# A change to a kernel

A Trainium2 kernel in raw Bass. Each change is traced through the code before it is run; then its result is given, and at the end why.

## The inputs

From the reference program:

~~~python
D_MODEL = 1024
BATCH = 1
SEQ = 512
DEPTH = 1
DEC_BATCH = 8
DEC_SEQ = 4
PAST_LEN = 1024
PAGE_SIZE = 128
NSA_HEADS = 16
NSA_GROUPS = 4
NSA_HPG = NSA_HEADS // NSA_GROUPS
NSA_DK = D_MODEL // NSA_HEADS
CMP_BLOCK = 32
CMP_STRIDE = 16
CMP_HID = 4 * NSA_DK
SEL_BLOCK = 64
N_SEL = 16
WINDOW = 512
FORCE_BONUS = 1e4
N_KV_SLOTS = 4
DIFF_HEADS = 8
DIFF_DD = D_MODEL // (2 * DIFF_HEADS)
DIFF_DV = 2 * DIFF_DD
D_FF = 4 * D_MODEL
NUM_BUCKETS = 32
MAX_DISTANCE = 128
Q_BLOCK = 128
EPS = 1e-6
NEG_INF = -1e30
TINY = 1e-30
SPLIT_SIZES = (NSA_HEADS * NSA_DK, 6 * NSA_GROUPS * NSA_DK, 3 * NSA_HEADS,
               2 * DIFF_HEADS * DIFF_DD, 2 * DIFF_HEADS * DIFF_DD, DIFF_HEADS * DIFF_DV,
               D_MODEL, D_MODEL)
SPLIT_POINTS = tuple(int(v) for v in np.cumsum(SPLIT_SIZES)[:-1])
N_IN = int(sum(SPLIT_SIZES))
kernel_name = "nsa_diffattn_gated_hybrid_step"
~~~

## The kernel

This version passes the check below. Parts that the changes do not touch are left out, as marked.

~~~python
import math
from contextlib import ExitStack
import numpy as np
import concourse.bass as bass
from concourse import mybir
from concourse.alu_op_type import AluOpType as ALU
F32 = mybir.dt.float32
F32R = mybir.dt.float32r
I32 = mybir.dt.int32
ACT = mybir.ActivationFunctionType
AX = mybir.AxisListType
P = 128
D_MODEL = 1024
SEQ = 512
DEC_B, DEC_T = 8, 4
N_DEC = DEC_B * DEC_T
TOKENS = SEQ + N_DEC
PAST = 1024
PAGE = 128
N_PAGES = PAST // PAGE
HEADS, GROUPS, DK = 16, 4, 64
HPG = HEADS // GROUPS
KVW = GROUPS * DK
CMP_BLOCK, CMP_STRIDE, CMP_HID = 32, 16, 256
# ... lines 25 to 35 left out
KT = D_MODEL // P
QT = SEQ // P
TT = QT + 1
CW = 512
# ... lines 40 to 43 left out
class Chain:
    def __init__(self, eng, sem, base=0):
        self.eng, self.sem, self.base, self.n = eng, sem, base, 0
    def __call__(self, ins):
        self.n += 1
        ins.then_inc(self.sem, 1)
        self.eng.wait_ge(self.sem, self.base + self.n)
class Space:
    def __init__(self, nc, ctx, stage):
        self.nc, self.ctx, self.stage, self.sems = nc, ctx, stage, []
        ctx.callback(self.clear)
    def sb(self, name, shape, dt=F32):
        return self.ctx.enter_context(self.nc.sbuf_tensor(f"{self.stage}_{name}", shape, dt))
    def ctx_sb(self, ctx, name, shape, dt=F32):
        return ctx.enter_context(self.nc.sbuf_tensor(f"{self.stage}_{name}", shape, dt))
    def ps(self, name, shape):
        return self.ctx.enter_context(self.nc.psum_tensor(f"{self.stage}_{name}", shape, F32))
    def sem(self, name):
        self.sems.append(self.nc.alloc_semaphore(f"{self.stage}_{name}"))
        return self.sems[-1]
# ... lines 64 to 66 left out
class Shared:
    def __init__(self, nc, ctx):
        s = Space(nc, ctx, "all")
        self.space = s
# ... lines 71 to 76 stand in the diff
        self.h_in = [s.sem(f"h_in{u}") for u in range(HEADS_AT_ONCE)]
        self.lv_in, self.laid_ahead = s.sem("lv_in"), s.sem("laid_ahead")
        self.consts_in, self.q_in, self.kc_in = s.sem("consts_in"), s.sem("q_in"), s.sem("kc_in")
        self.sel_in = [s.sem(f"sel_in{k}") for k in range(N_PAGES)]
# ... lines 81 to 83 left out
    def weights(self, ctx):
        s, nc = self.space, self.space.nc
        self.first = s.ctx_sb(ctx, "first", [P, 2 * KT * CW])
# ... lines 87 to 92 stand in the diff
    def early(self, ctx):
        s = self.space
        self.lv = s.ctx_sb(ctx, "lv", [P, 4, DD])
        self.gain = s.ctx_sb(ctx, "gain", [P, DV])
class Ahead:
    def __init__(self, s, ctx):
        self.win = s.ctx_sb(ctx, "win", [P, 2, WINDOW // P, 2 * KVW])
        self.dk = [s.ctx_sb(ctx, f"dk{k}", [P, 2, DHEADS * P]) for k in range(KEYS_AHEAD)]
        queries = s.ctx_sb(ctx, "queries", [2 * 32, D_MODEL])
        self.qn, self.qd = queries[0:2 * DEC_T, :], queries[32:32 + 2 * DEC_T, :]
        self.kc = s.ctx_sb(ctx, "kc", [P, KVW])
        self.con = s.ctx_sb(ctx, "con", [P, C_ALL])
        self.selw = s.ctx_sb(ctx, "selw", [CMPS, N_SLC])
        self.b_nsa = s.ctx_sb(ctx, "b_nsa", [P, DECW])
        self.b_win = s.ctx_sb(ctx, "b_win", [P, WINDOW + DEC_T])
        self.b_dif = s.ctx_sb(ctx, "b_dif", [P, NCOL])
        self.lam = s.ctx_sb(ctx, "lam", [P, 4])
KEY_PAGES, KEYS_AHEAD = 4, 1
# ... lines 111 to 117 stand in the diff
        sp.dma_start(a.b_nsa[rows, :], d["decb"][0:HEADS].rearrange("h t k -> (h t) k")).then_inc(g.consts_in, 16)
        sp.dma_start(a.b_win[rows, :], d["decb"][0:HEADS, :, PAST - WINDOW:NCOL].rearrange("h t k -> (h t) k")
                     ).then_inc(g.consts_in, 16)
        for j in range(2):
            heads = slice(HEADS + 4 * j, HEADS + 4 * j + 4)
            for m in range(2):
                at = rows.start + 32 * j + 16 * m
                sp.dma_start(a.b_dif[at:at + 16, :], d["decb"][heads, :, 0:NCOL].rearrange("h t k -> (h t) k")
                             ).then_inc(g.consts_in, 16)
# ... lines 127 to 131 left out
def page_values(sp, d, g, i):
    return [[sp.value_load(g.table[0:1, (2 * i + b) * N_PAGES + k:(2 * i + b) * N_PAGES + k + 1],
                           min_val=0, max_val=d["cache_nsa"].shape[0] - 1) for k in range(N_PAGES)] for b in range(2)]
def sel_load(sp, d, g, pages, ks):
    sel = g.big[:].rearrange("p b (k e) -> p b k e", k=N_PAGES)
    for k in ks:
        for b in range(2):
            sp.dma_start(sel[:, b, k, :], d["cache_nsa"][bass.ds(pages[b][k], 1), :, 2 * KVW:4 * KVW]
# ... lines 140 to 144 left out
def key_load(sp, d, g, pages, i, k):
    n = (N_PAGES * i + k) % KEY_PAGES
    for b in range(2):
        sp.dma_start(g.ahead.dk[n][:, b, :], d["cache_diff"][bass.ds(pages[b][k], 1), :, 0:1024]
                     .rearrange("n p e -> (n p) e")).then_inc(g.dk_in[n], 16)
def prompt_rows(g):
    return g.big[:, 1, :].rearrange("p (t c) -> p t c", t=QT)
def closing_loads(sp, d, g):
    sp.dma_start(g.big[:, 0, :].rearrange("p (k c) -> p k c", k=KT),
# ... lines 154 to 171 stand in the diff
Q_D, K_D, V_D, GA, GB = 2608, 3632, 4656, 5680, 6704
CHUNKS = (
    [(Q_N + CW * j, "query", "q", CW * j) for j in range(2)]
# ... lines 175 to 182 left out
FIRST_PAGES = 3
def bias_rows(d):
    t = d["kc_s"]
    return bass.AP(tensor=t.tensor, offset=t.offset, ap=[[BROW, HEADS + DHEADS], [1, BROW]])
def bias_strips(d, first, n):
    t = d["kc_s"]
    return bass.AP(tensor=t.tensor, offset=t.offset + first * BROW + BTOP - 384, ap=[[BROW, n], [-1, P], [1, STRIP]])
def project(nc, d, shared):
    with ExitStack() as ctx:
        s = Space(nc, ctx, "pj")
        x = shared.first[:, 0:TT * D_MODEL].rearrange("p (t c) -> p t c", t=TT)
# ... lines 194 to 212 left out
        hot = shared.first[0:BUCKETS + 1, TT * D_MODEL:TT * D_MODEL + BROW]
        brow = s.sb("brow", [24, BROW])
        ps = s.ps("ps", [P, TT, CW])
        pt = s.ps("pt", [P, 2, CW])
        ssum_set = s.sem("ssum_set")
        gains_in, table_in, heads_in = s.sem("gains_in"), s.sem("table_in"), s.sem("heads_in")
        x_in = [s.sem(f"x_in{t}") for t in range(TT)]
        x_sq, x_rstd = s.sem("x_sq"), s.sem("x_rstd")
        x_turned, x_hi, x_ready = s.sem("x_turned"), s.sem("x_hi"), s.sem("x_ready")
        mask_row, bias_mm, bias_row, bias_out = s.sem("mask_row"), s.sem("bias_mm"), s.sem("bias_row"), s.sem("bias_out")
# ... lines 223 to 228 left out
        gates_mm, gates_laid = s.sem("gates_mm"), s.sem("gates_laid")
        tile_done = s.sem("tile_done")
        bank_free = [s.sem(f"bank_free{t}") for t in range(TT)]
# ... lines 232 to 238 stand in the diff
        ORDER = [*range(NC - 2), NC, NC - 2, NC - 1]
        at_place = {c: x for x, c in enumerate(ORDER)}
        units = [(c, t) for c in ORDER for t in (QT, *range(QT))]
        def dests(c, t):
            name, at = (CHUNKS[c][2], CHUNKS[c][3]) if c < NC else ("g", 0)
            k = (at_place[c] * TT + (t + 1) % TT) % 3
# ... lines 245 to 260 left out
        @block.sync
        def _(sp):
# ... lines 263 to 273 left out
            sp.dma_start(tab[0:BUCKETS, :], d["rel_bias_table"]).then_inc(table_in, 16)
            sp.dma_start(hot, d["bucket_hot"]).then_inc(table_in, 16)
            sp.dma_start(w[:, 1, :, :], w_view[:, :, CHUNKS[1][0]:CHUNKS[1][0] + CW]).then_inc(w_in[1], 16)
            for j, name in enumerate(("nsa_q_gain", "diff_q_gain", "diff_k_gain", "nsa_k_gain")):
# ... lines 278 to 283 stand in the diff
            sp.wait_ge(bias_row, 4)
# ... lines 285 to 301 stand in the diff
                        flat = d[f"cmp_pe_{name}"].rearrange("l e -> (l e)").rearrange("(q a h i) -> a h i q", a=4, h=2, i=32)
                        for a in range(4):
                            for h in range(2):
                                sp.dma_start(shared.pe_t[32 * a:32 * a + 32, c - FIRST_PAGES - 8, h:2 * KT:2], flat[a, h, :, :]
                                             ).then_inc(shared.small_in, 16)
                if t == QT and NC - 2 <= c < NC:
                    k = c - (NC - 2)
                    sp.wait_ge(tile_done, TT * at_place[c] + 1)
# ... lines 310 to 314 left out
                if t == QT and c + 2 < NC:
                    sp.wait_ge(tile_done, TT * at_place[c] + 1)
# ... lines 317 to 322 left out
                    sp.wait_ge(y_ready, n_normed)
                else:
                    sp.wait_ge(bank_free[t], at_place[c] + 2)
                for dst, src in dests(c, t):
                    sp.dma_start(dst, src).then_inc(stored[n % 3], 16)
            sp.wait_ge(bias_out, 16 * 3)
            for k in range(3):
                sp.wait_ge(stored[k], stores[k])
        @block.scalar
        def _(act):
            def square(t):
                act.wait_ge(x_in[t], 16 if t < QT else 64)
                if t:
                    act.wait_ge(x_sq, t)
                nc.scalar.activation(squares[:], x[:, t, :], ACT.Square, accum_out=ssum[:, t:t + 1]).then_inc(x_sq, 1)
            def high_parts(k):
                act.wait_ge(x_turned, k + 1)
# ... lines 340 to 346 left out
            for t in range(2, TT):
# ... lines 348 to 353 left out
            nc.scalar.activation(rstd[:], ssum[:], ACT.Sqrt).then_inc(x_sq, 1)
            def split(c):
                act.wait_ge(w_in[c % 2], 16 * (c // 2 + (1 if c % 2 else 0)))
                if c >= 2:
                    act.wait_ge(tile_done, TT * (at_place[c - 2] + 1))
# ... lines 359 to 361 left out
            for first, n in ((0, HEADS), (HEADS, DHEADS)):
                act.dma_start(d["toep"][first:first + n, :, :], bias_strips(d, first, n)).then_inc(bias_out, 16)
# ... lines 364 to 367 left out
            for n, (c, t) in enumerate(units):
# ... lines 369 to 371 left out
                if (c, t) == (NC - 1, QT):
                    act.wait_ge(tile_done, n + 1)
                    act.wait_ge(shared.w1_in[0], 16 * 8)
                    nc.scalar.activation(shared.hi[:, 1, :], shared.big[:, 1, :], ACT.Copy).then_inc(shared.w1_hi, 1)
                if kind in ("query", "key", "key_value"):
                    a, b = (rws, cols) if kind != "key_value" else ((P, KVW) if t < QT else (64, P))
                    act.wait_ge(tile_done, n + 1)
# ... lines 379 to 385 left out
                if kind == "gate":
                    act.wait_ge(tile_done, n + 1)
                    if n >= 3:
                        act.wait_ge(stored[n % 3], store_level[n - 3])
                    nc.scalar.activation(y[0:rws, n % 3, 0:cols], ps[0:rws, t, 0:cols],
# ... lines 391 to 396 stand in the diff
            for t in range(TT):
                nc.vector.nop().then_inc(bank_free[t], 1)
# ... lines 399 to 406 left out
            dve.wait_ge(x_turned, KT + 1)
# ... lines 408 to 411 left out
            for j in range(4):
                dve.wait_ge(bias_mm, j + 1)
                nc.vector.tensor_copy(brow[:, 389 * j:389 * (j + 1)], ps[0:24, j, 0:389]).then_inc(bias_row, 1)
            dve.wait_ge(x_sq, TT)
            nc.vector.tensor_scalar(ssum[:], ssum[:], 1.0 / D_MODEL, EPS, ALU.mult, ALU.add).then_inc(x_rstd, 1)
# ... lines 417 to 421 left out
            dve.wait_ge(x_sq, TT + 1)
# ... lines 423 to 437 left out
            for n, (c, t) in enumerate(units):
# ... lines 439 to 444 left out
                if (c, t) == (NC - 1, QT):
                    dve.wait_ge(shared.w1_hi, 1)
                    nc.vector.tensor_tensor(shared.lo[:, 1, :], shared.big[:, 1, :], shared.hi[:, 1, :].bitcast(F32),
                                            ALU.subtract).then_inc(shared.w1_lo, 1)
                if kind != "gate":
                    dve.wait_ge(tile_done, n + 1)
                    if n >= 3:
                        dve.wait_ge(stored[k], store_level[n - 3])
                if kind in ("query", "key", "key_value"):
# ... lines 454 to 457 left out
                    nc.vector.tensor_reduce(stat[0:a, m, 0, 0:g], sq[0:a, m, 0:b].rearrange("p (g e) -> p g e", e=DK),
                                            AX.X, ALU.add).then_inc(summed, 1)
                    dve.wait_ge(summed, 2 * n_sq + 1)
                    nc.vector.tensor_scalar(stat[0:a, m, 0, 0:g], stat[0:a, m, 0, 0:g], rsq[0:a, t:t + 1], EPS,
                                            ALU.mult, ALU.add).then_inc(summed, 1)
                    if kind == "key_value":
                        raw = (slice(0, P), slice(KVW, CW)) if t < QT else (slice(64, P), slice(0, P))
                        nc.vector.tensor_scalar(y[raw[0], k, raw[1]], ps[raw[0], t, raw[1]], rstd[raw[0], t:t + 1], None,
                                                ALU.mult).then_inc(dve_step, 1)
# ... lines 467 to 474 left out
                    dve.wait_ge(bank_free[t], at_place[c] + 2)
# ... lines 476 to 479 left out
                elif kind == "plain":
                    nc.vector.tensor_scalar(y[:, k, 0:cols], ps[:, t, 0:cols], rstd[:, t:t + 1], None,
# ... lines 482 to 488 stand in the diff
                                    ).then_inc(shared.laid_ahead, 1)
        @block.tensor
        def _(pe):
# ... lines 492 to 494 left out
            for k in range(KT):
# ... lines 496 to 499 left out
                ins.then_inc(x_turned, 1)
# ... lines 501 to 505 left out
            ins.then_inc(x_turned, 1)
            pe.wait_ge(table_in, 32)
            pe.wait_ge(mask_row, 1)
            for j in range(4):
                pe.matmul(ps[0:24, j, 0:389], tab[:], hot[:, 389 * j:389 * (j + 1)], start=True, stop=True).then_inc(bias_mm, 1)
            pe.wait_ge(x_ready, KT + 1)
            def chunk(place, hi, lo, raw, split_waits=()):
                pe.wait_ge(bank_free[QT], place + 1)
# ... lines 514 to 517 left out
                ins.then_inc(tile_done, 1)
                for sem, level in split_waits:
                    pe.wait_ge(sem, level)
                for t in range(QT):
                    pe.wait_ge(bank_free[t], place + 1)
# ... lines 523 to 527 left out
                    ins.then_inc(tile_done, 1)
            def full(u, place, split_waits=()):
# ... lines 530 to 570 left out
CHP = SEQ // CMP_STRIDE
JP = CMP_STRIDE // 2
CHUNKS_PER_PAGE = PAGE // CMP_STRIDE
PAGES_AT_ONCE = 2 * N_PAGES
GW = P + 2
def compress(nc, d, shared):
    with ExitStack() as ctx:
        s = Space(nc, ctx, "cm")
        raw = [x.rearrange("p (q e) -> p q e", q=CMP_STRIDE) for x in (shared.first[:], shared.big[:].rearrange("p u c -> p (u c)"))]
# ... lines 580 to 591 left out
        sq = s.sb("sq", [P, KVW])
        stat = s.sb("stat", [P, 3, GROUPS])
        out = s.sb("out", [P, 2, KVW])
        pt = s.ps("pt", [P, 2, CW])
        ph = s.ps("ph", [P, 4, CW])
        pc = s.ps("pc", [P, 2, CW])
# ... lines 598 to 604 stand in the diff
        squared, summed, rooted, step_sem, out_ready = (
            s.sem(n) for n in ("squared", "summed", "rooted", "dve_step", "out_ready"))
        stored = [s.sem(f"stored{k}") for k in range(2)]
        block = ctx.enter_context(nc.Block())
        N_PAIRS = DEC_B // 2
        N_UNITS = 2 * N_PAIRS
        HALVES = 2 * N_UNITS
# ... lines 612 to 615 left out
        nsa_p_tokens = d["nsa_p"].rearrange("(c s a) e -> a c s e", s=4, a=4)
        rows_of = lambda n: P if n < N_UNITS else CHP
        laid_p = [x[:].rearrange("p j g c -> p (j g c)")[:, 0:JP * P].rearrange("p (j c) -> p j c", j=JP) for x in laid]
        def half_read(v):
# ... lines 620 to 628 stand in the diff
                    at = P * (n // 2)
                    sp.dma_start(d["kc_s" if n % 2 == 0 else "vc_s"][at:at + P, :], out[:, n % 2, :]).then_inc(stored[n % 2], 16)
                else:
                    sp.dma_start(d["kc_p" if n % 2 == 0 else "vc_p"], out[0:CHP, n % 2, :]).then_inc(stored[n % 2], 16)
# ... lines 633 to 649 stand in the diff
            for h in range(HEADS_AT_ONCE):
                load_head(sp, d, shared, h, h)
            for n in range(N_UNITS - 2, N_UNITS + 2):
                store(n)
# ... lines 654 to 660 stand in the diff
                act.wait_ge(w1_in[1], 16 * 8)
                nc.scalar.activation(w1h[1], raw_w1[1], ACT.Copy).then_inc(w1_hi, 1)
            def high_parts(v):
                if v >= 2:
                    act.wait_ge(*half_read(v - 2))
                for s2 in range(2):
                    js = slice(2 * s2, 2 * s2 + 2)
                    act.wait_ge(laid_out, 2 * v + s2 + 1)
                    nc.scalar.activation(xh[:, v % 2, js, :, 0:P], laid[v % 2][:, js, :, :], ACT.Copy).then_inc(x_hi, 1)
            def gelu(n):
                if n >= 2:
                    act.wait_ge(row_mm, n - 1)
                for ht in range(2):
                    act.wait_ge(hid_mm, 2 * n + ht + 1)
                    nc.scalar.activation(hid[:, n % 2, ht, :], ph[:, 2 * (n % 2) + ht, :], ACT.Gelu_apprx_tanh,
                                         bias=pe_h[:, 2 * (n % 2) + ht:2 * (n % 2) + ht + 1]).then_inc(hid_ready, 1)
            def norm(n):
                r = rows_of(n)
                act.wait_ge(row_mm, n + 1)
                if n >= 2:
                    act.wait_ge(summed, n)
                nc.scalar.activation(sq[0:r, :], pc[0:r, 0, 0:KVW], ACT.Square).then_inc(squared, 1)
                act.wait_ge(summed, n + 2)
                nc.scalar.activation(stat[0:r, 1, :], stat[0:r, 0, :], ACT.Sqrt).then_inc(rooted, 1)
            for v in range(HALVES):
                high_parts(v)
                if v == 0:
                    split()
                if v == 2:
                    act.wait_ge(pe_ready, 1)
                if v % 2 == 0 and v:
                    gelu(v // 2 - 1)
                if v % 4 == 3:
                    norm((v - 3) // 2)
            act.wait_ge(*half_read(HALVES - 2))
            for k in range(2):
                act.wait_ge(laid_out, LAID + k + 1)
                nc.scalar.activation(xph[k][:, :, 0:P], laid_p[k], ACT.Copy).then_inc(x_hi, 1)
            gelu(N_UNITS - 1)
            for k in range(2):
                act.wait_ge(hid_mm, 2 * N_UNITS + k + 1)
                nc.scalar.activation(hid_p[:, k, :], ph[:, k, 0:CMP_HID], ACT.Gelu_apprx_tanh).then_inc(hid_ready, 1)
            norm(N_UNITS)
        @block.vector
        def _(dve):
            step = Chain(dve, step_sem)
# ... lines 707 to 712 left out
            def split():
                dve.wait_ge(w1_hi, 2)
                nc.vector.tensor_tensor(w1l[1], raw_w1[1], w1h[1].bitcast(F32), ALU.subtract).then_inc(w1_lo, 1)
            def position():
                dve.wait_ge(pe_mm, 1)
# ... lines 718 to 721 left out
            def position_sums():
                dve.wait_ge(pe_mm, 2)
                nc.vector.tensor_copy(pe_h[:], ph[:, 2, 0:4]).then_inc(pe_ready, 1)
            def lay_out(v):
                n, jh = divmod(v, 2)
                pair, k = divmod(n, 2)
                if v >= 4 and k == 0 and jh == 0:
                    dve.wait_ge(raw_in[pair % 2], RAW_LEVEL(pair))
# ... lines 730 to 732 left out
                src = raw[pair % 2].rearrange("p (b s) e -> p b s e", b=4)
                for s2 in range(2):
                    nc.vector.transpose(turned_blocks(laid[v % 2][:, 2 * s2:2 * s2 + 2, :, :]),
# ... lines 736 to 742 stand in the diff
                                    raw[0][:, 0:4, KVW * k:KVW * (k + 1)]).then_inc(laid_out, 1)
            dve.wait_ge(shared.laid_ahead, 2)
            for s2 in range(2):
                nc.vector.nop().then_inc(laid_out, 1)
# ... lines 747 to 756 left out
            def rows(n):
# ... lines 758 to 761 left out
                if k:
                    nc.vector.tensor_copy(out[0:r, 1, :], pc[0:r, 1, 0:KVW]).then_inc(out_ready, 1)
                    return
                dve.wait_ge(squared, n // 2 + 1)
                nc.vector.tensor_reduce(stat[0:r, 0, :], sq[0:r, :].rearrange("p (g e) -> p g e", e=DK),
                                        AX.X, ALU.add).then_inc(summed, 1)
                dve.wait_ge(summed, n + 1)
                nc.vector.tensor_scalar(stat[0:r, 0, :], stat[0:r, 0, :], 1.0 / DK, EPS, ALU.mult, ALU.add).then_inc(summed, 1)
# ... lines 770 to 802 left out
        def _(pe):
# ... lines 804 to 834 left out
            for v in range(HALVES):
# ... lines 836 to 845 left out
                for j in range(4):
                    jp = 4 * jh + j
                    for ht in range(2):
                        col = slice(P * ht, P * (ht + 1))
                        o = ph[:, 2 * (n % 2) + ht, :].rearrange("p (g c) -> p g c", g=GROUPS)
                        for half in range(2):
# ... lines 852 to 854 left out
                            first, last = jp == 0 and half == 0, jp == JP - 1 and half == 1
# ... lines 856 to 894 left out
CHP = SEQ // CMP_STRIDE
# ... lines 896 to 909 left out
    for dst, src in ((dq[:, u, :, :], tok(d["qd"][0:SEQ, cols(0)])), (dk[:, u, :, :], tok(d["diff_p"][:, cols(0)])),
                     (dv[:, u, :, :], tok(d["diff_p"][:, cols(1)])),
                     (dstrip[:, u, :], d["toep"][bass.ds(h + HEADS, 1), :, 0:SEQ].rearrange("h p x -> (h p) x"))):
# ... lines 913 to 918 left out
def prompt_attention(nc, d, shared):
    with ExitStack() as ctx:
# ... lines 921 to 963 left out
        block = ctx.enter_context(nc.Block())
# ... lines 965 to 985 left out
        class Branch:
            def __init__(self, n):
# ... lines 988 to 996 left out
                n_keys, first, at = P * (t + 1), P * (QT - 1 - t), 2 * (1 - g % 2)
# ... lines 998 to 1044 left out
        def _(sp):
# ... lines 1046 to 1090 left out
        def _(pool):
            pool.wait_ge(combined, NH)
            step = Chain(pool, pool_step)
            for t in range(QT):
                for h in range(0, DHEADS, 2):
                    two = slice(h, h + 2)
                    step(nc.gpsimd.tensor_tensor(osq[:, two, :], ob[:, t, two, :], ob[:, t, two, :], ALU.mult))
                w = DV
                while w > 1:
                    w //= 2
                    step(nc.gpsimd.tensor_tensor(osq[:, :, 0:w], osq[:, :, 0:w], osq[:, :, w:2 * w], ALU.add))
                step(nc.gpsimd.tensor_scalar(ssum[:, DHEADS * t:DHEADS * (t + 1)], osq[:, :, 0], 1.0 / DV, EPS, ALU.mult, ALU.add))
                for h in range(0, DHEADS, 2):
                    step(nc.gpsimd.tensor_tensor(ob[:, t, h:h + 2, :], ob[:, t, h:h + 2, :],
                                                 gain[:].unsqueeze(1).to_broadcast([P, 2, DV]), ALU.mult))
            nc.gpsimd.nop().then_inc(o_sq, 1)
            pool.wait_ge(ob_scale, 1)
            for g in range(GROUPS):
                two = slice(2 * g, 2 * g + 2)
                for t in range(QT):
                    scale = ssum[:, DHEADS * t + 2 * g:DHEADS * t + 2 * g + 2].unsqueeze(2).to_broadcast([P, 2, DV])
                    step(nc.gpsimd.tensor_tensor(ob[:, t, two, :], ob[:, t, two, :], scale, ALU.mult))
                pool.wait_ge(merge_in, 32 * g + 32)
                for t in range(QT):
                    step(nc.gpsimd.tensor_tensor(ob[:, t, two, :], ob[:, t, two, :],
                                                 merge[:, 1, t, :].rearrange("p (h e) -> p h e", h=2), ALU.mult))
                for hp in range(2):
                    for t in range(QT):
                        mine = oa[:, g % 2, t, P * hp:P * (hp + 1)]
                        pool.wait_ge(combined, NH + 2 * QT * g + QT * hp + t + 1)
                        step(nc.gpsimd.tensor_tensor(mine, mine, merge[:, 0, t, P * hp:P * (hp + 1)], ALU.mult))
                        nc.gpsimd.tensor_tensor(mine, mine, ob[:, t, 2 * g + hp, :], ALU.add).then_inc(merged, 1)
        @block.tensor
        def _(pe):
            def stand():
                pe.sem_inc(begun_pe, 1)
            def place(x):
# ... lines 1128 to 1199 left out
        def _(act):
            act.wait_ge(lam_dot, 1)
            nc.scalar.activation(lam[:, 1:3], lam[:, 1:3], ACT.Exp).then_inc(lam_exp, 1)
            def exps(x):
                for a in range(2):
                    act.wait_ge(scored, 2 * x.n + a + 1)
                    tile = sc[:, x.n % 6, a, 0:x.width]
                    nc.scalar.activation(tile, tile, ACT.Exp, scale=-1.0, bias=nmax[:, x.n % 6, a:a + 1],
                                         accum_out=x.sums[a]).then_inc(probs, 1)
            def fill_copy(x):
                r = TURN[x]
                act.wait_ge(turned, r + 1)
                nc.scalar.activation(place_of(x), ps_t[:, r % 2, :], ACT.Copy).then_inc(copied["act"], 1)
            def copy(x):
                r = TURN[x.turns[0]]
                act.wait_ge(turned, r + 1)
                if x.free_level > 0:
                    act.wait_ge(valued, x.free_level)
                rows, w = x.values[0].shape[0], P * len(x.values)
                nc.scalar.activation(x.p_t[0][0:rows, 0:w], ps_t[0:rows, r % 2, 0:w], ACT.Copy).then_inc(copied["act"], 1)
            fill_copy(("q", 0, 0))
            for j in range(0, N + LAG, 2):
                if j < N:
                    exps(UNITS[j])
                for x in FILL.get(j, []):
                    if x[0] == "q":
                        fill_copy(x)
                if 0 <= j - LAG < N:
                    copy(UNITS[j - LAG])
                if j < N:
                    exps(UNITS[j + 1])
                if 0 <= j - LAG + 1 < N:
                    copy(UNITS[j - LAG + 1])
                if j == NH + NG + 2:
                    act.wait_ge(o_sq, 1)
                    nc.scalar.activation(ssum[:], ssum[:], ACT.Sqrt).then_inc(o_root, 1)
        @block.vector
        def _(dve):
# ... lines 1238 to 1284 left out
            def combine_branches(x):
# ... lines 1286 to 1292 left out
                nc.vector.tensor_reduce(oa[:, x.u, x.t, P * x.hp:P * (x.hp + 1)].rearrange("p (h e) -> p h e", h=2),
                                        part[:, x.m % 2, :].rearrange("p (h b e) -> p h e b", h=2, e=DK),
                                        AX.X, ALU.add).then_inc(combined, 1)
# ... lines 1296 to 1331 left out
PAIRS = DEC_B // 2
ROWS = P // 2
NCOL = PAST + DEC_T
CMPS = ROWS
# ... lines 1336 to 1348 stand in the diff
        g = h // HPG % 2
        c[r, C_NSA + DK * g:C_NSA + DK * (g + 1)] = 1.0
# ... lines 1351 to 1354 left out
def select_weights():
    c0 = np.arange(CMPS)[:, None] * CMP_STRIDE
    s0 = np.arange(N_SLC)[None, :] * SEL_BLOCK
    shared = np.clip(np.minimum(c0 + CMP_BLOCK, s0 + SEL_BLOCK) - np.maximum(c0, s0), 0, None)
    return (shared / CMP_BLOCK).astype(np.float32)
# ... lines 1360 to 1362 left out
KEYS_FIRST = 2
def decode_steps():
    out = []
    for i in range(PAIRS):
# ... lines 1367 to 1371 left out
        out += [(i, "sel", k, 0) for k in range(6, N_PAGES)]
        out += [(i, "win", k, 0) for k in range(WINDOW // P)]
        out += [(i, "dif_n", 0, m) for m in range(4)]
        first = KEYS_FIRST if i + 1 < PAIRS else N_PAGES
        out += key_steps(0, first) + [(i, *x) for x in VALUE_STEPS] + key_steps(first, N_PAGES)
    return out + [(PAIRS - 1, *x) for x in DIFF_STEPS]
def decode_attention(nc, d, shared):
    with ExitStack() as ctx:
# ... lines 1380 to 1383 left out
        con, selw, b_nsa, b_win, b_dif = ahead.con, ahead.selw, ahead.b_nsa, ahead.b_win, ahead.b_dif
# ... lines 1385 to 1411 left out
        table, ident = shared.table, shared.ident
# ... lines 1413 to 1419 left out
        q_in, kc_in, sel_in, win_in, dk_in, consts_in = (
# ... lines 1421 to 1433 left out
        step_sem = s.sem("dve_step")
        block = ctx.enter_context(nc.Block())
# ... lines 1436 to 1453 left out
        after = lambda table, n: {g + n: i for g, i in table.items()}
# ... lines 1455 to 1495 left out
        def _(sp):
# ... lines 1497 to 1530 left out
            for i in range(PAIRS - 1):
                if i:
                    shared.pages.append(page_values(sp, d, shared, i + 1))
                pages, following = shared.pages[i:i + 2]
# ... lines 1535 to 1555 left out
            i, pages = PAIRS - 1, shared.pages[PAIRS - 1]
# ... lines 1557 to 1572 left out
        def _(pool):
            for i in pairs:
                at = 2 * DEC_T * i + SEQ
                pool.wait_ge(nsa_out, i + 1)
                for b in range(2):
                    pool.dma_start(d["oa"][at + DEC_T * b:at + DEC_T * (b + 1), :].rearrange("t (h e) -> h t e", e=DK),
                                   o_n[ROWS * b:ROWS * (b + 1), :]).then_inc(nsa_stored, 16)
                if i + 1 < PAIRS:
                    pool.wait_ge(diff_out, i + 1)
                    for b in range(2):
                        store_diff(pool, i, b)
            pool.wait_ge(nsa_stored, 32 * PAIRS)
            pool.wait_ge(diff_stored, 64 * (PAIRS - 1))
        @block.tensor
        def _(pe):
            def stand():
                pe.sem_inc(begun_pe, 1)
            def turn(g):
                i, kind, k, m = STEPS[g]
                bank = ps_t[:, g % 4, :]
                if kind in ("sel", "win"):
                    src, arrived = (sel, sel_in) if kind == "sel" else (win, win_in)
# ... lines 1595 to 1765 left out
        def _(act):
            def exp(i, kind, tile, n):
                act.wait_ge(max_ready, 4 * i + n)
                nc.scalar.activation(tile, tile, ACT.Exp, scale=-1.0, bias=nm[:, kind, 3:4],
                                     accum_out=rs[:, kind:kind + 1]).then_inc(probs, 1)
            for g in range(TAIL):
                if g < N and owner[g] == "act":
                    act.wait_ge(turned, g + 1)
                    for rows, cols in pieces(g):
                        ins = nc.scalar.activation(slot[rows, g % 4, cols], ps_t[rows, g % 4, cols], ACT.Copy)
                    ins.then_inc(copied["act"], 1)
                if g in EXP_DIF:
                    exp(EXP_DIF[g], 3, s_dif[:], 4)
                if g in EXP_CMP:
                    exp(EXP_CMP[g], 0, s_cmp[:], 1)
                if g in EXP_SEL:
                    exp(EXP_SEL[g], 1, s_sel[:], 2)
                if g in EXP_WIN:
                    exp(EXP_WIN[g], 2, s_win[:], 3)
                if g in ROOT_AT:
                    act.wait_ge(o_sq, 2 * ROOT_AT[g] + 2)
                    nc.scalar.activation(rr[:, 7:8], rr[:, 6:7], ACT.Sqrt).then_inc(o_root, 1)
            act.wait_ge(diff_out, PAIRS)
            store_diff(act, PAIRS - 1, 1)
        @block.vector
        def _(dve):
# ... lines 1792 to 1950 left out
def finish(nc, d, shared):
    with ExitStack() as ctx:
# ... lines 1953 to 1978 left out
        consts_in = s.sem("consts_in")
# ... lines 1980 to 1991 left out
        step_sem, zeroed, second_part = (s.sem(n) for n in ("dve_step", "zeroed", "second_part"))
        block = ctx.enter_context(nc.Block())
        rows = lambda t: P if t < QT else N_DEC
        NU = HALF // 256
# ... lines 1996 to 2019 left out
        def _(sp):
            def load(n):
                if n >= 2:
                    sp.wait_ge(w_split, n - 1)
                src, k = piece(n)
                sp.dma_start(w[:, n % 2, :].rearrange("p (k c) -> p k c", k=k), src).then_inc(w_in[n % 2], 16)
            def load_rows(t):
                src = d["x_prompt"][P * t:P * (t + 1), :] if t < QT else d["x_sample"]
                sp.dma_start(h[0:rows(t), t, :], src).then_inc(h_in[t], 16)
            for k in range(2):
                some = slice(4 * k, 4 * k + 4)
                sp.dma_start(wo_raw[1][:, some, :], w_o[:, some, CW:2 * CW]).then_inc(wo_in[1 + k], 16)
                load_rows(k)
            sp.dma_start(gain[:], spread(d["mlp_norm"], P)).then_inc(consts_in, 16)
            for t in range(2, TT):
                load_rows(t)
            sp.wait_ge(wo_lo, 4)
            for k in range(2):
                for j, name in enumerate(("ga", "oa", "gb", "ob")):
                    sp.dma_start(more[k][:, j, :], d[name][SEQ:TOKENS, CW * k:CW * (k + 1)]).then_inc(sample_in[k], 16)
            load(0)
            sp.wait_ge(turned, TURN["o", QT, 1] + 1)
            for n in range(1, N_ALL):
                load(n)
            for t in range(TT):
                sp.wait_ge(y_ready, TT + t + 1)
                dst = d["y_prompt"][P * t:P * (t + 1), :] if t < QT else d["y_sample"]
                sp.dma_start(dst, h[0:rows(t), t, :]).then_inc(y_out, 16)
            sp.wait_ge(y_out, 16 * TT)
        @block.gpsimd
        def _(pool):
            for k in range(2):
                b = more[k]
                pool.wait_ge(sample_in[k], 64)
                nc.gpsimd.tensor_tensor(b[:, 2, :], b[:, 2, :], b[:, 3, :], ALU.mult).then_inc(second_part, 1)
            for b in range(DEC_B):
                pool.wait_ge(w_hi, 3 + 3 * b)
                pool.dma_start(d["win_s"][b, 0:WINDOW - DEC_T, :], d["cache_win"][b, DEC_T:WINDOW, :]).then_inc(window_kept, 16)
            pool.wait_ge(window_kept, 16 * DEC_B)
        @block.scalar
        def _(act):
# ... lines 2061 to 2108 left out
            for half in range(2):
                first = 2 * NU * half
# ... lines 2111 to 2126 left out
        def _(dve):
# ... lines 2128 to 2142 left out
            def add(t, half):
# ... lines 2144 to 2226 left out
            for half in range(2):
                first = 2 * NU * half
# ... lines 2229 to 2263 left out
        def _(pe):
# ... lines 2265 to 2363 left out
            for half in range(2):
                first = 2 * NU * half
# ... lines 2366 to 2383 left out
        shared = Shared(nc, ctx)
# ... lines 2385 to 2427 left out
    for source, (name, shape) in VIEWS.items():
# ... lines 2429 to 2432 left out
    for name, shape in SCRATCH.items():
        d[name] = nc.dram_tensor(f"scratch_{name}", shape, F32, kind="Internal").ap()
    for name, shape, _ in OUTPUTS:
# ... lines 2436 to 2439 left out
~~~

## The check

Each version is built for the chip and then run in the instruction-level simulator with its race detector on. The run must end, and the outputs must be finite and agree with the reference within bounds. A version can fail by a data race, a semaphore race, a deadlock, NaN or inf, wrong values, a read of memory that it has not written, or a refusal by the build. The simulator fills memory that was never written with NaN and refuses most reads of bytes that still belong to an earlier tile. The race detector takes semaphore waits and drains, with what follows from them, as order. Queue order serves between TensorE's matmuls and transposes, except in the row-tile case below; on another engine it does not order a compute instruction's write after an earlier compute instruction's read, whatever the distance. It also counts as data races, when nothing orders them, two engines on one PSUM bank and 32-partition quadrant, reads included; two matmuls from different row tiles of one tiling mode into one bank and quadrant; and two Pool instructions in which different Q7 cores both read or both write the same 16 partitions, the cores being counted from each operand's start partition. A wait on an engine's compute instruction covers its earlier compute instructions. Most reads of SBUF or PSUM bytes last written under another tensor's name are refused, padding included.

## Change 1, to the kernel above

~~~diff
--- before.py
+++ after.py
@@ -71,6 +71,7 @@
         self.big = s.sb("big", [P, 2, KT * CW])
         self.ident = s.sb("ident", [P, P])
         self.table = s.sb("table", [1, DEC_B * N_PAGES], I32)
+        self.ids_in, self.ids_ready = s.sem("ids_in"), s.sem("ids_ready")
         self.ident_in, self.table_in, self.small_in = s.sem("ident_in"), s.sem("table_in"), s.sem("small_in")
         self.w1_in = [s.sem(f"w1_in{k}") for k in range(2)]
         self.w1_hi, self.w1_lo, self.pages_in = s.sem("w1_hi"), s.sem("w1_lo"), s.sem("pages_in")
@@ -87,6 +88,10 @@
         self.hi = s.ctx_sb(ctx, "hi", [P, 2, KT * CW], F32R)
         self.lo = s.ctx_sb(ctx, "lo", [P, 2, KT * CW], F32R)
         self.pe_t = s.ctx_sb(ctx, "pe_t", [P, 2, 2 * KT])
+        self.page_ids = s.ctx_sb(ctx, "page_ids", [P, DEC_B * N_PAGES], I32)
+        self.first_rows = s.ctx_sb(ctx, "first_rows", [P, 8])
+        self.own_ids = s.ctx_sb(ctx, "own_ids", [P, 2, 2 * N_PAGES])
+        self.row_ids = s.ctx_sb(ctx, "row_ids", [P, 2 * N_PAGES, 4], I32)
         self.w2 = s.ctx_sb(ctx, "w2", [P, 2, 2, DK])
         self.k_gain = s.ctx_sb(ctx, "k_gain", [P, DK])
         self.laid = s.ctx_sb(ctx, "laid", [P, JP // 2, GROUPS, P])
@@ -111,7 +116,7 @@
 N_CONSTS = 14
 def constant_loads(sp, d, g):
     a = g.ahead
-    sp.dma_start(a.con[:], d["decode_constants"]).then_inc(g.consts_in, 16)
+    sp.dma_start(a.con[:], d["decode_constants"][:, 0:C_ALL]).then_inc(g.consts_in, 16)
     sp.dma_start(a.selw[:], d["select_weights"]).then_inc(g.consts_in, 16)
     for b in range(2):
         rows = slice(ROWS * b, ROWS * (b + 1))
@@ -154,18 +159,13 @@
                  d["w_o"].rearrange("(k p) n -> p k n", p=P)[:, :, 0:CW]).then_inc(g.wo_in[0], 16)
     for t in range(QT):
         sp.dma_start(prompt_rows(g)[:, t, :], d["oa"][P * t:P * (t + 1), :]).then_inc(g.o_in[t], 16)
-def page_load(nc, sp, g, d, dst, pair, i, arrived):
-    page = sp.value_load(g.table[0:1, PAGES_AT_ONCE * pair + i:PAGES_AT_ONCE * pair + i + 1],
-                         min_val=0, max_val=d["cache_nsa"].shape[0] - 1)
-    tokens = d["cache_nsa"].rearrange("n (c s a) e -> n a c s e", s=4, a=4)
-    block, at = divmod(i, 4)
-    for a in range(4):
-        rows = slice(32 * a + CHUNKS_PER_PAGE * at, 32 * a + CHUNKS_PER_PAGE * (at + 1))
-        sp.dma_start(dst[rows, 4 * block:4 * block + 4, :], tokens[bass.ds(page, 1), a, :, :, 0:2 * KVW]
-                     .rearrange("n c s e -> (n c) s e")).then_inc(arrived, 16)
+def page_rows(nc, g, d, dst, pair, block, s, arrived):
+    rows = d["cache_nsa"].rearrange("n t (h e) -> (n t h) e", h=2)
+    nc.gpsimd.indirect_dma_start(dst[:, 4 * block + s, :], None, rows,
+                                 bass.IndirectOffsetOnAxis(ap=g.row_ids[:, 4 * pair + block, s:s + 1], axis=0)
+                                 ).then_inc(arrived, 16)
 def turned_blocks(dst):
     return dst.rearrange("p h g (b r) -> p b g h r", r=32)
-PAGE_ORDER = [i for at in range(4) for i in range(at, 2 * N_PAGES, 4)]
 def spread(ap, n):
     return bass.AP(tensor=ap.tensor, offset=ap.offset, ap=[[0, n]] + [list(x) for x in ap.ap][-1:])
 Q_N, KV_N, G_N = 0, 1024, 2560
@@ -232,7 +232,7 @@
         squared, summed, rooted = s.sem("squared"), s.sem("summed"), s.sem("rooted")
         y_ready = s.sem("y_ready")
         stored = [s.sem(f"stored{k}") for k in range(3)]
-        dve_step, act_step = s.sem("dve_step"), s.sem("act_step")
+        dve_step, act_step, ids_step = s.sem("dve_step"), s.sem("act_step"), s.sem("ids_step")
         block = ctx.enter_context(nc.Block())
         rows = lambda t: P if t < QT else N_DEC
         KH = KT // 2
@@ -278,6 +278,8 @@
                 sp.dma_start(heads_gain[:, j, :], spread(d[name], P)).then_inc(heads_in, 16)
             sp.dma_start(wg[:], w_view[:, :, G_N:G_N + 48]).then_inc(wg_in, 16)
             sp.dma_start(shared.table[:], d["page_table"]).then_inc(shared.table_in, 16)
+            sp.dma_start(shared.page_ids[:], spread(d["page_table"], P)).then_inc(shared.ids_in, 16)
+            sp.dma_start(shared.first_rows[:], d["decode_constants"][:, C_ALL:C_ALL + 8]).then_inc(shared.ids_in, 16)
             sp.dma_start(shared.k_gain[:], spread(d["nsa_k_gain"], P)).then_inc(shared.small_in, 16)
             for k, name in enumerate("kv"):
                 sp.dma_start(shared.w2[:, k, :, :], d[f"cmp_w2_{name}"].rearrange("(h p) n -> p h n", p=P)).then_inc(shared.small_in, 16)
@@ -285,17 +287,8 @@
             sp.dma_start(bias_rows(d), brow[:]).then_inc(rows_out, 16)
             sp.dma_start(d["decb"], bass.AP(tensor=brow, offset=DEC_T - 1, ap=[[BROW, 24], [-1, DEC_T], [1, DECW]])
                          ).then_inc(bias_out, 16)
-            pages = shared.first[:].rearrange("p (j e) -> p j e", j=CMP_STRIDE)
             n_normed = 0
             for n, (c, t) in enumerate(units):
-                if t == 0 and FIRST_PAGES <= c < FIRST_PAGES + 8:
-                    if c == FIRST_PAGES:
-                        sp.wait_ge(shared.table_in, 16)
-                        sp.wait_ge(x_turned, KT + 1)
-                        sp.wait_ge(x_sq, TT)
-                        sp.wait_ge(bias_mm, 4)
-                    for i in PAGE_ORDER[2 * (c - FIRST_PAGES):2 * (c - FIRST_PAGES) + 2]:
-                        page_load(nc, sp, shared, d, pages, 0, i, shared.pages_in)
                 if t == 0 and FIRST_PAGES + 8 <= c < FIRST_PAGES + 10:
                     name = "kv"[c - FIRST_PAGES - 8]
                     with nc.allow_non_contiguous_dma("the position embedding, by contraction row"):
@@ -391,6 +384,27 @@
                                          ACT.Sigmoid, scale=rstd[0:rws, t:t + 1]).then_inc(bank_free[t], 1)
                 if t == QT - 1 and c + 2 < NC:
                     split(c + 2)
+        @block.gpsimd
+        def _(pool):
+            step = Chain(pool, ids_step)
+            ids, own, place = shared.row_ids, shared.own_ids, shared.first_rows
+            pool.wait_ge(shared.ids_in, 16 * 2)
+            for x in range(4):
+                step(nc.gpsimd.tensor_scalar(own[:, min(x, 1), :], shared.page_ids[:, x:DEC_B * N_PAGES:4], place[:, 4 + x:5 + x], None,
+                                             ALU.mult))
+                if x:
+                    step(nc.gpsimd.tensor_tensor(own[:, 0, :], own[:, 0, :], own[:, 1, :], ALU.add))
+            for s4 in range(4):
+                nc.gpsimd.tensor_scalar(ids[:, :, s4], own[:, 0, :], place[:, s4:s4 + 1], None, ALU.add).then_inc(shared.ids_ready, 1)
+            pool.wait_ge(shared.ids_ready, 4)
+            pool.wait_ge(x_turned, KT + 1)
+            pool.wait_ge(x_sq, TT)
+            pool.wait_ge(bias_mm, 4)
+            pages = shared.first[:].rearrange("p (q e) -> p q e", q=CMP_STRIDE)
+            for n in range(16):
+                if n % 2 == 0:
+                    pool.wait_ge(tile_done, TT * at_place[FIRST_PAGES + n // 2] + 1)
+                page_rows(nc, shared, d, pages, 0, n // 4, n % 4, shared.pages_in)
         @block.vector
         def _(dve):
             step = Chain(dve, dve_step)
@@ -482,7 +496,7 @@
                                             ALU.mult).then_inc(bank_free[t], 1)
                 if t == QT - 1 and c + 2 < NC:
                     split(c + 2)
-            dve.wait_ge(shared.pages_in, 64 * PAGES_AT_ONCE)
+            dve.wait_ge(shared.pages_in, 16 * 16)
             first = shared.first[:].rearrange("p (b s e) -> p b s e", b=4, s=4)
             for s2 in range(2):
                 nc.vector.transpose(turned_blocks(shared.laid[:, 2 * s2:2 * s2 + 2, :, :]), first[:, :, s2, 0:KVW]
@@ -598,7 +612,7 @@
         filled, pe_mm, pe_copied, pe_ready = (s.sem(n) for n in ("filled", "pe_mm", "pe_copied", "pe_ready"))
         w1_in, w1_hi, w1_lo = shared.w1_in, shared.w1_hi, shared.w1_lo
         laid_out = s.sem("laid_out")
-        raw_in = [s.sem(f"raw_in{u}") for u in range(2)]
+        raw_in, prompt_in = [s.sem(f"raw_in{u}") for u in range(2)], s.sem("prompt_in")
         turned, x_hi, x_lo = s.sem("turned"), s.sem("x_hi"), s.sem("x_lo")
         behind, half_done = s.sem("behind"), s.sem("half_done")
         hid_mm, hid_ready, hid_turned, row_mm = s.sem("hid_mm"), s.sem("hid_ready"), s.sem("hid_turned"), s.sem("row_mm")
@@ -620,9 +634,6 @@
             return (hid_mm, v + 1) if v % 2 else (half_done, v // 2 + 1)
         @block.sync
         def _(sp):
-            def load(pair):
-                for i in PAGE_ORDER:
-                    page_load(nc, sp, shared, d, raw[pair % 2], pair, i, raw_in[pair % 2])
             def store(n):
                 sp.wait_ge(out_ready, n + 1)
                 if n < N_UNITS:
@@ -633,17 +644,11 @@
             for j, name in enumerate(("lambda_q1", "lambda_k1", "lambda_q2", "lambda_k2")):
                 sp.dma_start(shared.lv[:, j, :], spread(d[name], P)).then_inc(shared.lv_in, 16)
             sp.dma_start(shared.gain[:], spread(d["diff_subln"], P)).then_inc(shared.lv_in, 16)
-            sp.wait_ge(w1_lo, 2)
-            sp.wait_ge(pe_mm, 1)
-            load(1)
-            for pair in range(2, N_PAIRS):
-                sp.wait_ge(laid_out, 8 * (pair - 1))
-                load(pair)
-                store(2 * pair - 4)
-                store(2 * pair - 3)
+            for n in range(N_UNITS - 4):
+                store(n)
             sp.wait_ge(laid_out, 8 * (N_PAIRS - 1))
             for a in range(4):
-                sp.dma_start(raw[0][32 * a:32 * a + CHP, 0:4, :], nsa_p_tokens[a, :, :, 0:2 * KVW]).then_inc(raw_in[0], 16)
+                sp.dma_start(raw[0][32 * a:32 * a + CHP, 0:4, :], nsa_p_tokens[a, :, :, 0:2 * KVW]).then_inc(prompt_in, 16)
             for n in range(N_UNITS - 4, N_UNITS - 2):
                 store(n)
             sp.wait_ge(laid_out, LAID)
@@ -654,7 +659,17 @@
             for k in range(2):
                 sp.wait_ge(stored[k], 16 * (N_PAIRS + 1))
         STORED = lambda n: 16 * (n // 2)
-        RAW_LEVEL = lambda pair: 64 * PAGES_AT_ONCE * ((pair + 1) // 2)
+        RAW_LEVEL = lambda pair: 16 * 16 * ((pair + 1) // 2)
+        @block.gpsimd
+        def _(pool):
+            pool.wait_ge(shared.ids_ready, 4)
+            pool.wait_ge(w1_lo, 2)
+            pool.wait_ge(pe_mm, 1)
+            for pair in range(1, N_PAIRS):
+                if pair > 1:
+                    pool.wait_ge(laid_out, 8 * (pair - 1))
+                for n in range(16):
+                    page_rows(nc, shared, d, raw[pair % 2], pair, n // 4, n % 4, raw_in[pair % 2])
         @block.scalar
         def _(act):
             def split():
@@ -736,7 +751,7 @@
                                         src[:, :, 2 * jh + s2, KVW * k:KVW * (k + 1)]).then_inc(laid_out, 1)
             def lay_prompt(k):
                 if k == 0:
-                    dve.wait_ge(raw_in[0], RAW_LEVEL(N_PAIRS - 2) + 16 * 4)
+                    dve.wait_ge(prompt_in, 16 * 4)
                 dve.wait_ge(x_hi, LAID - 2 + 2 * k)
                 dve.wait_ge(x_lo, LAID - 2 + 2 * k)
                 nc.vector.transpose(laid_p[k].rearrange("p (s h) (g r) -> p s g h r", h=2, r=CHP),
@@ -1336,13 +1351,15 @@
 C_GROUP, C_STACK, C_IDX, C_WIN, C_MAP, C_NSA, C_DIFF = 0, 128, 192, 209, 213, 215, 343
 C_ALL = 855
 def decode_constants():
-    c = np.zeros((P, C_ALL), np.float32)
+    c = np.zeros((P, C_ALL + 8), np.float32)
     for r in range(P):
         b, x = divmod(r, ROWS)
         h, t = divmod(x, DEC_T)
         for y in range(ROWS):
             c[r, C_GROUP + ROWS * b + y] = float(x // (HPG * DEC_T) == y // (HPG * DEC_T) and y % DEC_T == t)
         c[r, C_STACK + 32 * b + 16 * (x // 32) + x % 16] = 1.0
+        c[r, C_ALL:C_ALL + 4] = [2 * (CMP_STRIDE * (r % CHUNKS_PER_PAGE) + 4 * s4 + r // 32) for s4 in range(4)]
+        c[r, C_ALL + 4 + r % 32 // CHUNKS_PER_PAGE] = 2 * PAGE
         c[r, C_IDX:C_IDX + N_SLC] = np.arange(N_SLC)
         c[r, C_WIN:C_WIN + DEC_T] = [NEG if j <= t else 0.0 for j in range(DEC_T)]
         c[r, C_MAP + x // 16 % 2] = 1.0
~~~

### Trace

1. The hunks in order.
- `Shared`: new semaphores `ids_in`, `ids_ready`.
- `weights`: new tiles `page_ids` [128,64] I32, `first_rows` [128,8], `own_ids` [128,2,16], `row_ids` [128,16,4] I32.
- `constant_loads`: `con` reads columns 0:C_ALL.
- `page_load` and `PAGE_ORDER` go; `page_rows` is an indirect DMA on Pool.
- `project`: semaphore `ids_step`; loads of `page_ids` and `first_rows`; the page block goes from sync, with waits on `table_in`, `x_turned`, `x_sq`, `bias_mm`; a Pool block computes ids and loads pair 0; DVE's `pages_in` level becomes 256.
- `compress`: `prompt_in` added; sync loses `load`, and the waits on `w1_lo`, `pe_mm` and two on `laid_out`; Pool loads pairs 1 to 3; `RAW_LEVEL` changes; `lay_prompt` waits `prompt_in`.
- `decode_constants`: eight more columns.

2. Space: the new tiles take 256 + 32 + 128 + 256 = 672 bytes a partition. The growth is small and the total cannot be formed from the printed lines.

3. Are the row numbers right? The old load put `tokens[page, a, c, s]`, token 16c+4s+a, in partition 32a+8·at+c, slot 4·block+s. The new constant is `2 * (CMP_STRIDE * (r % CHUNKS_PER_PAGE) + 4 * s4 + r // 32)`, with c = r%8 and a = r//32. Partition 45 with s=2 gives c=5, a=1, token 89, row 178 within the page. Its `at` is 13//8 = 1, so column C_ALL+5 is 256. A page holds 128 tokens of two 512-wide halves, 256 rows, and h=0 is the first half, the old `0:2 * KVW`. The number is right.

4. Is the page right? `page_ids[:, x:64:4]` has 16 elements, j → table entry 4j+x. The old entry was 16·pair+4·block+at; the new index j=`4 * pair + block` with x=at is the same entry. Trip x=0 writes `own[:, 0]`; x=1,2,3 write `own[:, 1]` and add it. Only the partition's own x has a non-zero factor. The integers stay far below 2^24 for any cache of fewer than 65536 pages, so fp32 arithmetic is exact. The mapping closes.

5. Pool order in the id arithmetic. Each of the seven operations passes through `step`, which waits on `ids_step`, so rewriting `own[:, 1]` follows the add that read it. All operands start at partition 0, so each core stays in its own 16 partitions. The last four write disjoint columns of `row_ids`, each incrementing `ids_ready`, and `pool.wait_ge(shared.ids_ready, 4)` precedes the DMAs. Inputs are awaited by `ids_in >= 32`, two loads of 16. SBUF operands only, so Pool's bar on PSUM does not matter. Closed.

6. Shapes of the loads. `spread(d["page_table"], P)` takes the last dimension; the same view fills `table` [1,64], so it is 64 long. `first_rows` gets columns 855:863 of a builder array now 863 wide; the declaration of that input in the program is left out. The indirect destination `dst[:, 4 * block + s, :]` is [128,512] and the source row is 512. The Trainium skill's DMA page assigns indirect DMA to GpSimd, where it is issued. Closed for the printed lines.

7. Does pair 0 overwrite `first` too soon? It holds `x` and `hot`. Pool waits `x_turned` 9, `x_sq` 5, `bias_mm` 4: the transposes, the squares and the bias matmuls. It then waits `tile_done` 5·3+1 = 16 for n=0, up to 5·10+1 = 51 for n=14 (chunks 3 to 10, if they stand in order). PE reaches those without Pool. The DVE reader waits `pages_in` 256 = 16 DMAs × 16. No race, no cycle.

8. Pairs 1 to 3. `RAW_LEVEL`: pair 1 256 on `raw_in[1]`, pair 2 256 on `raw_in[0]`, pair 3 512 on `raw_in[1]`. Pair 1 goes over `big` after `w1_lo` 2 and `pe_mm` 1, as sync did. Pair 2 waits `laid_out` 8, eight increments per pair, so pair 0's reads of `first` are over. Pair 3 waits 16, which follows DVE's wait for pair 1's 256, so no increment mixes into that wait. Closed.

9. The prompt load. Sync waits `laid_out` 24 before writing `raw[0]`, after pair 2's reads. The four DMAs raise `prompt_in` to 64 and `dve.wait_ge(prompt_in, 16 * 4)` reads that. Keeping it off `raw_in[0]` avoids two issuers on one semaphore. Closed.

10. Sync's stores. Before: `store(0)`, `store(1)`, then 2 and 3, with `laid_out` waits between. Now 0 to 3, then `laid_out` 24. Each waits `out_ready`; DVE and PE get their pairs from Pool, which waits on nothing from sync in `compress`. No cycle.

11. The waits removed with the page block. `x_turned`, `x_sq`, `bias_mm` moved to Pool; `w1_lo`, `pe_mm` and `laid_out` moved too. `sp.wait_ge(shared.table_in, 16)` did not: no added line names `table_in`. Does anything still need it?

12. The load stays: `sp.dma_start(shared.table[:], d["page_table"]).then_inc(shared.table_in, 16)`. Readers stay as well: `page_values` runs `sp.value_load(g.table[0:1, ...])`, called in decode as `page_values(sp, d, shared, i + 1)`. Formerly sync's wait in `project` preceded every later sync read. Could `ids_in` stand in? It counts DMAs into `page_ids` and `first_rows`. The Trainium skill's DMA page says that DMAs on one queue complete in no guaranteed order and only the full semaphore count shows that data landed. Sync's closing waits, `bias_out` and `stored[k]`, belong to other DMAs.

13. Other places to find the wait: the printed part of decode's sync has none, nor does `page_values`, nor compress's sync. The `pe.wait_ge(table_in, 32)` in `project` is the local `table_in = s.sem("table_in")` for the bias table. Sync lines of `prompt_attention` and parts of decode's are left out, including the first calls of `page_values`; a wait there would close the point. On the printed lines it stays open: likely a DMA write to `table` and a sync read with nothing between, on every schedule for the race detector.

14. Weighing. Row numbers, semaphore levels, buffer reuse and Pool chaining all close. The riskiest new write, pair 0 over `x`, is closed by the three waits in step 7. The one fault found is the lost wait on `table_in`: the values read would be correct because the load is long finished, so the symptom would be a reported data race on `table`, not wrong pages. The left-out sync lines leave real doubt. The forecast is a data race, held with moderate confidence.

Verdict before the run: it fails with a data race (chance of passing: 45 in 100).

### Result

The version failed with a semaphore race.

~~~text
SemaphoreRace: Pool (I-17638) clears semaphore 103:all_table_in from 16 to 0 but is not ordered after these increments of it, which may then land after it:
  SP (I-72) (incremented it to 16)
~~~

## Trying a fix

Steps 11 to 13 found the lost wait. The message shows it at the clear: SP's load (I-72) raises `all_table_in` to 16, and Pool (I-17638) clears it unordered. Sync must wait for 16 before `project` ends, which also orders later `value_load` reads.

~~~diff
--- before.py
+++ after.py
@@ -319,4 +319,5 @@
                 for dst, src in dests(c, t):
                     sp.dma_start(dst, src).then_inc(stored[n % 3], 16)
+            sp.wait_ge(shared.table_in, 16)
             sp.wait_ge(bias_out, 16 * 3)
             for k in range(3):
~~~

Sync again waits for the full count of its own load, so the clear and the later reads of `table` follow the increment. The load depends on nothing after it, so the wait brings no cycle, no space and no new count. What remains is a second fault that the first hid, perhaps in the Pool loads or the left-out lines; the printed levels of `pages_in`, `raw_in`, `prompt_in` and `ids_in` all match their waits, which weighs for a pass. Chance of passing: 88 in 100.

The patched version passed the check.

The pass confirms that one wait on `shared.table_in` was enough; the patched version was not run on a chip. The patch cures the fault and keeps all of the change. "Sync must wait for 16 before `project` ends" is too narrow: the same wait at the head of `compress`'s sync, ahead of its `shared.lv` loads, would also come before the clear. For the clear alone, a wait for 16 on Pool before it would also do.

## Why change 1 failed

The rule that decides the case comes from the message: a clear must be ordered after every earlier increment of its semaphore. `Space` sets the clear up with `ctx.callback(self.clear)` for each semaphore it allocates. Before the change, sync's wait at `c == FIRST_PAGES` in the page block gave that order, for the clear and for the reads of `table` alike.

On a chip the load is issued early and the clear comes at the end, so a late increment is improbable. The wait is nevertheless missing there too. No chip run shows harm.

The trace in hindsight. Steps 11 to 13 reached the lost wait, but step 13 followed it only to the readers: "a DMA write to `table` and a sync read with nothing between, on every schedule". The run reported a semaphore race and no data race on `table`, so the forecast named the wrong kind of failure. The message also answers step 13's doubt about the left-out sync lines: a wait there for 16 on `table_in` would have ordered the increment before the clear. The reads of `table` come before that clear, at the end of `build`, and the run did not report them. The place no step visited is `Space`: `ctx.callback(self.clear)` with `self.sems.append(...)`. It shows that `table_in` is cleared whoever reads `table`, which pointed to a semaphore race. Step 14's "the symptom would be a reported data race on `table`" fails with it. Step 5's reading of the `ids_ready` wait before Pool's DMAs holds. The counts of steps 7 and 8 stand on recount: 16·16 = 256, 5·3+1 = 16, 5·10+1 = 51. Step 4's "far below 2^24" is too strong near its own bound of 65536 pages, where the integers come close to 2^24; they stay below it, so its conclusion that the arithmetic is exact holds.

To carry over. When a block is removed or moved to another engine, list each semaphore its waits named; a DMA increment that no remaining wait or drain, with what follows from them, orders before a clear of its semaphore races with that clear, even if no reader of the data is affected.
